# Attention inner loop: score products issued two units ahead, with PE and Vector step order rearranged to match

A Trainium2 kernel in raw Bass, reviewed for correctness before it was run.

## The reference

~~~python
import jax
import jax.numpy as jnp
from jax import lax
import numpy as np
D_MODEL = 1024
BATCH = 1
SEQ = 512
DEPTH = 2
GRID_W = 64
CTX_LEN = 256
HEAD_DIM = 64
FOURIER_GROUPS = 4
FOURIER_GROUP_DIM = 64
FOURIER_WIDTH = FOURIER_GROUPS * FOURIER_GROUP_DIM
RET_HEADS = 4
RET_DK = 64
RET_DV = 64
RET_QK_WIDTH = RET_HEADS * RET_DK
RET_WIDTH = RET_HEADS * RET_DV
RET_CHUNK = 128
ATT_HEADS = 8
ATT_KV_HEADS = 2
ATT_GROUP = ATT_HEADS // ATT_KV_HEADS
ATT_WIDTH = ATT_HEADS * HEAD_DIM
ATT_KV_WIDTH = ATT_KV_HEADS * HEAD_DIM
WINDOW = 128
ATT_BLOCK = 128
KEY_SPAN = ATT_BLOCK + 2 * WINDOW
D_MIX = FOURIER_WIDTH + RET_WIDTH + ATT_WIDTH
D_FF = 2816
N_MOD = 9
ROPE_BASE = 10000.0
ROPE_AXIS_PAIRS = HEAD_DIM // 4
NORM_EPS = 1e-6
NEG_INF = -1e30
IN_SIZES = (FOURIER_WIDTH, RET_QK_WIDTH, RET_QK_WIDTH, RET_WIDTH, RET_WIDTH, ATT_WIDTH, ATT_KV_WIDTH, ATT_KV_WIDTH)
IN_OFFSETS = tuple(int(o) for o in np.cumsum(IN_SIZES)[:-1])
D_IN = int(sum(IN_SIZES))
kernel_name = 'hybrid_fourier_retention_swa_macaron_dit'
def rms_norm(x, w):
    xf = x.astype(jnp.float32)
    y = xf * lax.rsqrt(jnp.mean(xf * xf, axis=-1, keepdims=True) + NORM_EPS) * w.astype(jnp.float32)
    return y.astype(x.dtype)
def modulate(h, shift, scale):
    return h * (1.0 + scale) + shift
def swiglu(h, w_in, w_out):
    gate, up = jnp.split(h @ w_in, 2, axis=-1)
    return (jax.nn.silu(gate) * up) @ w_out
def to_heads(t, n_heads):
    return t.reshape(t.shape[0], t.shape[1], n_heads, t.shape[2] // n_heads)
def axial_rope_angles(length):
    rows = length // GRID_W
    row = jnp.repeat(jnp.arange(rows, dtype=jnp.float32), GRID_W)
    col = jnp.tile(jnp.arange(GRID_W, dtype=jnp.float32), rows)
    inv_freq = ROPE_BASE ** (-jnp.arange(ROPE_AXIS_PAIRS, dtype=jnp.float32) / ROPE_AXIS_PAIRS)
    ang = jnp.stack([row[:, None] * inv_freq, col[:, None] * inv_freq], axis=1)
    return jnp.cos(ang), jnp.sin(ang)
def apply_axial_rope(x, cos, sin):
    b, l, h, d = x.shape
    xr = x.astype(jnp.float32).reshape(b, l, h, 2, 2, ROPE_AXIS_PAIRS)
    x1, x2 = xr[..., 0, :], xr[..., 1, :]
    cs, sn = cos[:, None], sin[:, None]
    out = jnp.stack([x1 * cs - x2 * sn, x2 * cs + x1 * sn], axis=-2)
    return out.reshape(b, l, h, d).astype(x.dtype)
def fourier_mix(u):
    b, l, _ = u.shape
    g = u.astype(jnp.float32).reshape(b, l, FOURIER_GROUPS, FOURIER_GROUP_DIM)
    y = jnp.fft.fft2(g, axes=(1, 3), norm='ortho').real
    return y.reshape(b, l, FOURIER_WIDTH).astype(u.dtype)
def retention_scan(q, k, v, log_gamma, state0):
    b, l, h, _ = q.shape
    dv = v.shape[-1]
    n = l // RET_CHUNK
    cl = RET_CHUNK
    def chunks(t):
        return t.reshape(b, n, cl, h, t.shape[-1]).transpose(1, 0, 3, 2, 4)
    qc, kc, vc = chunks(q), chunks(k), chunks(v)
    pos = jnp.arange(cl, dtype=jnp.float32)
    diff = pos[:, None] - pos[None, :]
    causal = diff >= 0
    intra_decay = jnp.where(causal[None], jnp.exp(jnp.where(causal, diff, 0.0)[None] * log_gamma[:, None, None]), 0.0)
    q_decay = jnp.exp((pos + 1.0)[None] * log_gamma[:, None])
    k_decay = jnp.exp((cl - 1.0 - pos)[None] * log_gamma[:, None])
    chunk_decay = jnp.exp(cl * log_gamma)
    scores = jnp.einsum('nbhik,nbhjk->nbhij', qc, kc) * intra_decay
    intra = jnp.einsum('nbhij,nbhjv->nbhiv', scores, vc)
    kv = jnp.einsum('nbhjk,hj,nbhjv->nbhkv', kc, k_decay, vc)
    def step(state, kv_chunk):
        return state * chunk_decay[None, :, None, None] + kv_chunk, state
    state_final, state_in = lax.scan(step, state0, kv)
    cross = jnp.einsum('nbhik,nbhkv->nbhiv', qc, state_in) * q_decay[None, None, :, :, None]
    out = (intra + cross).transpose(1, 0, 3, 2, 4).reshape(b, l, h, dv)
    return out, state_final
def bidirectional_retention(q_lat, k_lat, v_lat, q_ctx, k_ctx, v_ctx, log_gamma):
    f32 = jnp.float32
    scale = RET_DK ** -0.5
    q_lat, v_lat, q_ctx, v_ctx = q_lat.astype(f32), v_lat.astype(f32), q_ctx.astype(f32), v_ctx.astype(f32)
    k_lat = k_lat.astype(f32) * scale
    k_ctx = k_ctx.astype(f32) * scale
    state0 = jnp.zeros((q_lat.shape[0], RET_HEADS, RET_DK, RET_DV), f32)
    outs_lat = []
    outs_ctx = []
    for direction in range(2):
        if direction == 0:
            rev = lambda t: t
        else:
            rev = lambda t: jnp.flip(t, axis=1)
        o_c, s_c = retention_scan(rev(q_ctx), rev(k_ctx), rev(v_ctx), log_gamma[direction], state0)
        o_l, _ = retention_scan(rev(q_lat), rev(k_lat), rev(v_lat), log_gamma[direction], s_c)
        outs_ctx.append(rev(o_c))
        outs_lat.append(rev(o_l))
    return outs_lat[0] + outs_lat[1], outs_ctx[0] + outs_ctx[1]
def retention_output(o, gate, gn_w):
    b, l = o.shape[0], o.shape[1]
    mu = jnp.mean(o, axis=-1, keepdims=True)
    var = jnp.mean(jnp.square(o - mu), axis=-1, keepdims=True)
    on = ((o - mu) * lax.rsqrt(var + NORM_EPS)).reshape(b, l, RET_WIDTH) * gn_w.astype(jnp.float32)
    return (jax.nn.silu(gate.astype(jnp.float32)) * on).astype(gate.dtype)
def windowed_attention_latent(q, k, v, k_ctx, v_ctx, sink):
    b, s = q.shape[0], q.shape[1]
    nb = s // ATT_BLOCK
    f32 = jnp.float32
    qb = q.astype(f32).reshape(b, nb, ATT_BLOCK, ATT_KV_HEADS, ATT_GROUP, HEAD_DIM) * (HEAD_DIM ** -0.5)
    pad = ((0, 0), (WINDOW, WINDOW), (0, 0), (0, 0))
    kp = jnp.pad(k.astype(f32), pad)
    vp = jnp.pad(v.astype(f32), pad)
    block_start = jnp.arange(nb) * ATT_BLOCK
    key_idx = block_start[:, None] + jnp.arange(KEY_SPAN)[None, :]
    kw = kp[:, key_idx]
    vw = vp[:, key_idx]
    key_pos = key_idx - WINDOW
    q_pos = block_start[:, None] + jnp.arange(ATT_BLOCK)[None, :]
    rel = key_pos[:, None, :] - q_pos[:, :, None]
    valid = (jnp.abs(rel) <= WINDOW) & (key_pos[:, None, :] >= 0) & (key_pos[:, None, :] < s)
    s_loc = jnp.einsum('bnqhgd,bnkhd->bnhgqk', qb, kw)
    s_loc = jnp.where(valid[None, :, None, None], s_loc, NEG_INF)
    s_ctx = jnp.einsum('bnqhgd,bchd->bnhgqc', qb, k_ctx.astype(f32))
    sink_l = sink.astype(f32).reshape(1, 1, ATT_KV_HEADS, ATT_GROUP, 1, 1)
    m = jnp.maximum(jnp.maximum(s_loc.max(-1, keepdims=True), s_ctx.max(-1, keepdims=True)), sink_l)
    p_loc = jnp.exp(s_loc - m)
    p_ctx = jnp.exp(s_ctx - m)
    denom = p_loc.sum(-1, keepdims=True) + p_ctx.sum(-1, keepdims=True) + jnp.exp(sink_l - m)
    o = jnp.einsum('bnhgqk,bnkhd->bnqhgd', p_loc / denom, vw) + jnp.einsum('bnhgqc,bchd->bnqhgd', p_ctx / denom, v_ctx.astype(f32))
    return o.reshape(b, s, ATT_WIDTH).astype(q.dtype)
def context_attention(q, k, v, sink):
    b, l = q.shape[0], q.shape[1]
    f32 = jnp.float32
    qg = q.astype(f32).reshape(b, l, ATT_KV_HEADS, ATT_GROUP, HEAD_DIM) * (HEAD_DIM ** -0.5)
    sc = jnp.einsum('blhgd,bmhd->bhglm', qg, k.astype(f32))
    sink_l = sink.astype(f32).reshape(1, ATT_KV_HEADS, ATT_GROUP, 1, 1)
    m = jnp.maximum(sc.max(-1, keepdims=True), sink_l)
    p = jnp.exp(sc - m)
    denom = p.sum(-1, keepdims=True) + jnp.exp(sink_l - m)
    o = jnp.einsum('bhglm,bmhd->blhgd', p / denom, v.astype(f32))
    return o.reshape(b, l, ATT_WIDTH).astype(q.dtype)
def token_mix(h_lat, h_ctx, w_in, w_o, log_gamma, gn_w, sink, rope_cos, rope_sin, need_ctx_out):
    f_l, rq_l, rk_l, rv_l, rg_l, aq_l, ak_l, av_l = jnp.split(h_lat @ w_in, IN_OFFSETS, axis=-1)
    f_c, rq_c, rk_c, rv_c, rg_c, aq_c, ak_c, av_c = jnp.split(h_ctx @ w_in, IN_OFFSETS, axis=-1)
    rq_l = apply_axial_rope(to_heads(rq_l, RET_HEADS), rope_cos, rope_sin)
    rk_l = apply_axial_rope(to_heads(rk_l, RET_HEADS), rope_cos, rope_sin)
    ret_l, ret_c = bidirectional_retention(rq_l, rk_l, to_heads(rv_l, RET_HEADS), to_heads(rq_c, RET_HEADS), to_heads(rk_c, RET_HEADS), to_heads(rv_c, RET_HEADS), log_gamma)
    y_ret = retention_output(ret_l, rg_l, gn_w)
    aq_l = apply_axial_rope(to_heads(aq_l, ATT_HEADS), rope_cos, rope_sin)
    ak_l = apply_axial_rope(to_heads(ak_l, ATT_KV_HEADS), rope_cos, rope_sin)
    ak_c = to_heads(ak_c, ATT_KV_HEADS)
    av_c = to_heads(av_c, ATT_KV_HEADS)
    y_att = windowed_attention_latent(aq_l, ak_l, to_heads(av_l, ATT_KV_HEADS), ak_c, av_c, sink)
    y_f = fourier_mix(f_l)
    out_lat = jnp.concatenate([y_f, y_ret, y_att], axis=-1) @ w_o
    if not need_ctx_out:
        return out_lat, None
    y_c = jnp.concatenate([fourier_mix(f_c), retention_output(ret_c, rg_c, gn_w), context_attention(to_heads(aq_c, ATT_HEADS), ak_c, av_c, sink)], axis=-1)
    return out_lat, y_c @ w_o
def setup_inputs(seed: int = 0) -> dict:
    key = jax.random.key(seed)
    ks = jax.random.split(key, 16)
    nrm = jax.random.normal
    f32 = jnp.float32
    x = nrm(ks[0], (BATCH, SEQ, D_MODEL), f32)
    c = nrm(ks[1], (BATCH, D_MODEL), f32)
    ctx = nrm(ks[2], (BATCH, CTX_LEN, D_MODEL), f32)
    c_ctx = nrm(ks[3], (D_MODEL,), f32)
    norm_w = 1.0 + 0.05 * nrm(ks[4], (DEPTH, 3, D_MODEL), f32)
    w_ada = nrm(ks[5], (DEPTH, D_MODEL, N_MOD * D_MODEL), f32) * (0.5 * D_MODEL ** -0.5)
    b_ada = 0.02 * nrm(ks[6], (DEPTH, N_MOD * D_MODEL), f32)
    ffn_w_in = nrm(ks[7], (DEPTH, 2, D_MODEL, 2 * D_FF), f32) * (D_MODEL ** -0.5)
    ffn_w_out = nrm(ks[8], (DEPTH, 2, D_FF, D_MODEL), f32) * (D_FF ** -0.5)
    w_in = nrm(ks[9], (DEPTH, D_MODEL, D_IN), f32) * (D_MODEL ** -0.5)
    w_o = nrm(ks[10], (DEPTH, D_MIX, D_MODEL), f32) * (D_MIX ** -0.5)
    base_logit = jnp.asarray(np.log(2.0 ** (5.0 + np.arange(RET_HEADS)) - 1.0).astype(np.float32))
    ret_decay = base_logit[None, None, :] + 0.1 * nrm(ks[11], (DEPTH, 2, RET_HEADS), f32)
    ret_gn_w = 1.0 + 0.05 * nrm(ks[12], (DEPTH, RET_WIDTH), f32)
    attn_sink = 0.5 * nrm(ks[13], (DEPTH, ATT_HEADS), f32)
    final_norm_w = 1.0 + 0.05 * nrm(ks[14], (D_MODEL,), f32)
    return {'x': x, 'c': c, 'ctx': ctx, 'c_ctx': c_ctx, 'norm_w': norm_w, 'w_ada': w_ada, 'b_ada': b_ada,
            'ffn_w_in': ffn_w_in, 'ffn_w_out': ffn_w_out, 'w_in': w_in, 'w_o': w_o, 'ret_decay': ret_decay,
            'ret_gn_w': ret_gn_w, 'attn_sink': attn_sink, 'final_norm_w': final_norm_w}
def reference(x, c, ctx, c_ctx, norm_w, w_ada, b_ada, ffn_w_in, ffn_w_out, w_in, w_o, ret_decay, ret_gn_w, attn_sink, final_norm_w):
    rope_cos, rope_sin = axial_rope_angles(x.shape[1])
    cond_lat = jax.nn.silu(c)
    cond_ctx = jax.nn.silu(c_ctx)
    h = x
    hc = ctx
    for layer in range(DEPTH):
        need_ctx_out = layer < DEPTH - 1
        mod = (cond_lat @ w_ada[layer] + b_ada[layer]).reshape(x.shape[0], N_MOD, 1, D_MODEL)
        mod_c = (cond_ctx @ w_ada[layer] + b_ada[layer]).reshape(N_MOD, 1, D_MODEL)
        lm = [mod[:, i] for i in range(N_MOD)]
        cm = [mod_c[i] for i in range(N_MOD)]
        h = h + 0.5 * lm[2] * swiglu(modulate(rms_norm(h, norm_w[layer, 0]), lm[0], lm[1]), ffn_w_in[layer, 0], ffn_w_out[layer, 0])
        hc = hc + 0.5 * cm[2] * swiglu(modulate(rms_norm(hc, norm_w[layer, 0]), cm[0], cm[1]), ffn_w_in[layer, 0], ffn_w_out[layer, 0])
        y, yc = token_mix(modulate(rms_norm(h, norm_w[layer, 1]), lm[3], lm[4]),
                          modulate(rms_norm(hc, norm_w[layer, 1]), cm[3], cm[4]),
                          w_in[layer], w_o[layer], jax.nn.log_sigmoid(ret_decay[layer].astype(jnp.float32)),
                          ret_gn_w[layer], attn_sink[layer], rope_cos, rope_sin, need_ctx_out)
        h = h + lm[5] * y
        h = h + 0.5 * lm[8] * swiglu(modulate(rms_norm(h, norm_w[layer, 2]), lm[6], lm[7]), ffn_w_in[layer, 1], ffn_w_out[layer, 1])
        if need_ctx_out:
            hc = hc + cm[5] * yc
            hc = hc + 0.5 * cm[8] * swiglu(modulate(rms_norm(hc, norm_w[layer, 2]), cm[6], cm[7]), ffn_w_in[layer, 1], ffn_w_out[layer, 1])
    return rms_norm(h, final_norm_w)
_drawn_inputs = setup_inputs
def setup_inputs(seed=0):
    import zlib
    import numpy as np
    out = dict(_drawn_inputs(seed))
    spreads = {}
    factors = {'ret_gn_w': 8.0, 'attn_sink': 44.893}
    for name, (base, spread) in spreads.items():
        noise = np.random.default_rng([zlib.crc32(name.encode()), seed]).standard_normal(out[name].shape)
        drawn = base * np.exp(spread * noise) if base else spread * noise
        out[name] = jnp.asarray(drawn.astype(out[name].dtype))
    for name, factor in factors.items():
        out[name] = (out[name] * factor).astype(out[name].dtype)
    return out
~~~

## The kernel before

This version passed the check below.

Parts that the change does not touch are left out, as marked.

~~~python
import numpy as np
import concourse.bass as bass
from concourse import mybir
from contextlib import ExitStack
P = 128
D = 1024
KD = D // P
SEQ = 512
CTX = 256
TOK = SEQ + CTX
DEPTH = 2
DFF = 2816
HALF = DFF // P // 2
NMOD = 9
MT = NMOD * KD
HD = 64
RH = 4
AH = 8
EPS = 1e-6
NEG = -1e30
U_D = 896
WIN_TILES = 16
F_T, RQ_T, RK_T, RV_T, RG_T, AQ_T, AK_T, AV_T = 0, 2, 4, 6, 8, 10, 14, 15
ROPE_TILES = [2, 3, 4, 5, 10, 11, 12, 13, 14]
AQ_COL = 1280
KV_HEADS = 2
GROUP = AH // KV_HEADS
ADA_FIRST = 16
ADA_PAIRS = {(0, 0, 0): (16, 11, 1), (0, 0, 1): (40, 11, 1), (0, 1, 0): (64, 11, 1),
             (1, 0, 0): (88, 11, 3), (1, 0, 1): (116, 11, 3)}
def constants():
# ... lines 32 to 41 left out
    small = np.concatenate([
        ident, block, ident - block,
        np.block([[c64, z], [z, c64]]), np.block([[s64, z], [z, s64]]),
        np.tile(np.eye(32)[:, :2], (4, 1))], axis=1)
# ... lines 46 to 57 left out
def transformer(nc, x, c, ctx_in, c_ctx, norm_w, w_ada, b_ada, ffn_w_in, ffn_w_out, w_in, w_o,
                ret_decay, ret_gn_w, attn_sink, final_norm_w, dft, small, window, dist, rope, out):
    f32, f32r = mybir.dt.float32, mybir.dt.float32r
    ALU = mybir.AluOpType
    ACT = mybir.ActivationFunctionType
    AX = mybir.AxisListType
    ds = bass.ds
    ctx = ExitStack()
    with ctx:
        def sem(name):
            return ctx.enter_context(nc.semaphore(name))
# ... lines 69 to 72 left out
        slab = ctx.enter_context(nc.sbuf_tensor("slab", [P, total // 4], f32))
# ... lines 74 to 81 left out
        def sb(name, shape, dt=f32):
            return ctx.enter_context(nc.sbuf_tensor(name, shape, dt))
# ... lines 84 to 157 left out
        pg = [ctx.enter_context(nc.psum_tensor(f"pg{i}", [P, 1024], f32)) for i in range(2)]
        pn = ctx.enter_context(nc.psum_tensor("pn", [P, 1024], f32))
        p67 = ctx.enter_context(nc.psum_tensor("p67", [P, 1024], f32))
# ... lines 161 to 187 left out
        NS = 3 * DEPTH
# ... lines 189 to 305 left out
        RET_POST = 20
        def local_keys(n):
            if n >= SEQ // P:
                return 0, 0
# ... lines 310 to 315 left out
        def _(sp):
# ... lines 317 to 346 left out
            for i, (kind, l, m, hf, units, kt) in enumerate(phases):
# ... lines 348 to 364 left out
                if kind in ("in", "out"):
                    for a, e, b, layer in ada_runs(i, units // 2):
                        if i == 0 and a == 0:
# ... lines 368 to 373 left out
                            sp.dma_start(dist_sb[:, :], dist).then_inc(s_vec, 16)
                            sp.dma_start(sink[:, :], attn_sink.rearrange("l n -> (l n)").partition_broadcast(P)
                                         ).then_inc(s_vec, 16)
                            sp.dma_start(lg[:, :], ret_decay.rearrange("l d n -> (l d n)").partition_broadcast(P)
# ... lines 378 to 382 left out
                elif kind == "win":
                    for n in range(WIN_TILES):
# ... lines 385 to 390 left out
                        if AQ_T <= n < AK_T:
                            sp.wait_ge(s_w[n % 2], j0 + n // 2)
                            for v in range(KV_HEADS):
                                c0 = AQ_COL + (v * GROUP + n - AQ_T) * HD
                                src = w_in[l][:, c0:c0 + HD].rearrange("(k p) n -> p k n", p=P)
                                sp.dma_start(raw[:, n % 2, 0:KD, v * HD:(v + 1) * HD], src
# ... lines 397 to 418 left out
        def _(pool):
# ... lines 420 to 424 left out
            for l in range(DEPTH):
                tq = TOK if l < DEPTH - 1 else SEQ
                for hd in range(RH):
                    b = hd % 2
                    own, oth = slice(HD * b, HD * b + HD), slice(HD - HD * b, 2 * HD - HD * b)
                    k, q = z[own, RK_T + hd // 2, :], z[own, RQ_T + hd // 2, 0:tq]
                    pool.wait_ge(s_rh[l], hd + 1)
# ... lines 432 to 434 left out
                for v in range(KV_HEADS):
                    own = slice(HD * v, HD * v + HD)
                    pool.wait_ge(s_kh[l], 2 * v + 2)
                    for half in range(2):
                        low(ak_lo[v][HD * half:HD * half + HD, :], z[own, AK_T, :], ak_hi[v][own, :]
                            ).then_inc(s_kl[l], 1)
                for t in range(GROUP):
                    pool.wait_ge(s_qh[l], t + 1)
                    for v in range(KV_HEADS):
                        own, oth = slice(HD * v, HD * v + HD), slice(HD - HD * v, 2 * HD - HD * v)
                        st = aq_st[t % 2][v]
                        low(st[oth, 0:tq], z[own, AQ_T + t, 0:tq], st[own, 0:tq]).then_inc(s_ql[l], 1)
        @blk.tensor
        def _(pe):
            def split_product(s, kt, i, hi, lo, t, before):
                parts = [(0, SEQ)] + ([(SEQ, TOK)] if t == TOK else [])
                last = None
                for k in range(kt):
                    if before is not None:
                        before(k)
                    for n, (w, v) in enumerate(((whi, hi), (whi, lo), (wlo, hi))):
                        for p0, p1 in parts:
                            last = nc.tensor.matmul(pg[s][:, p0:p1], w[:, s, k], v[:, k, p0:p1],
                                                    start=(k == 0 and n == 0), stop=(k == kt - 1 and n == 2))
                last.then_inc(s_unit[s], 1)
# ... lines 460 to 482 left out
            for tt in range(TOK // P):
# ... lines 484 to 486 left out
                for k in range(KD):
                    last = nc.tensor.transpose(pg[tt % 2][:, k * P:(k + 1) * P], xtok[:, tt, k * P:(k + 1) * P],
                                               ident)
                last.then_inc(s_xT, 1)
# ... lines 491 to 512 left out
            def mix(i, l):
                nt = TOK // P if l < DEPTH - 1 else SEQ // P
                tq = nt * P
                for s in range(2):
                    pe.wait_ge(s_free[s], read_value(i, WIN_TILES // 2 - 1))
                pe.wait_ge(s_zr[l], len(ROPE_TILES))
                for tt in range(nt):
                    if tt >= 2:
# ... lines 521 to 528 left out
                for ft in range(2):
                    dst = (pn, pg[0])[ft]
                    for tt in range(nt):
                        for cs in range(2):
# ... lines 533 to 549 left out
                pe.wait_ge(s_y[l], 2)
                spare = [pg[1], pn]
                def free_slot(turn):
                    what, r = ret_turns[turn - 2]
# ... lines 554 to 574 left out
                def values(r):
                    hd, jt = ret_steps[r]
                    p0 = HD * (hd % 2)
                    pe.wait_ge(s_sd[l], r + 1)
                    o = (pg[0], p67)[hd // 2]
                    w = vret[:, jt, hd * HD:(hd + 1) * HD]
                    last = nc.tensor.matmul(o[p0:p0 + HD, 0:SEQ], w, sdec[:, r % 2, 0:SEQ],
# ... lines 582 to 586 left out
                for turn, (what, r) in enumerate(ret_turns):
                    if what == "variance":
                        if r == 1:
                            values(len(ret_steps) - 1)
                        variance(turn, r)
                    else:
# ... lines 593 to 597 left out
                pe.wait_ge(s_kl[l], 2 * KV_HEADS)
                def att_scores(q):
                    n, t, s = units[q]
                    lo, nk = local_keys(n)
                    if q >= 2:
                        pe.wait_ge(s_p[l], q - 1)
                    if q % pair_units(l) == 0:
                        pe.wait_ge(s_ql[l], KV_HEADS * (t + 1))
                    w = aq_st[t % 2][s][:, n * P:(n + 1) * P]
                    if nk:
                        c0 = SEQ - nk * P
                        sides = ([(c0, 0)] if n > 0 else []) + ([(SEQ - P, 1)] if n < SEQ // P - 1 else [])
                        for part_, (k, first_) in enumerate(((ak_hi, True), (ak_lo, False))):
                            nc.tensor.matmul(pg[q % 2][:, c0:SEQ], w, k[s][:, lo * P:(lo + nk) * P], start=first_,
                                             stop=False, skip_group_check=True)
                        for c, side in sides:
                            nc.tensor.matmul(pg[q % 2][:, c:c + P], ident_r[:, :], window_r[:, side], start=False,
                                             stop=(c, side) == sides[-1], skip_group_check=True)
                    nc.tensor.matmul(pg[q % 2][:, SEQ:TOK], w, ak_hi[s][:, SEQ:TOK], start=True, stop=False)
                    nc.tensor.matmul(pg[q % 2][:, SEQ:TOK], w, ak_lo[s][:, SEQ:TOK], start=False, stop=True
                                     ).then_inc(s_as[l], 1)
                def att_transpose(q):
                    n, t, s = units[q]
                    nk, nb = local_keys(n)[1], max(local_keys(n)[1], 1)
                    pe.wait_ge(s_p[l], q + 1)
                    if q >= 1:
                        pe.wait_ge(s_ptc[l], q)
                        pe.wait_ge(s_ptl[l], q)
                    for j in range(nk + 2):
                        dst = j * P if j < nb else 512 + (j - nb) * P
                        last = nc.tensor.transpose(pn[:, dst:dst + P], prob[:, q % 2, j * P:(j + 1) * P], ident)
                    last.then_inc(s_pt[l], 1)
                def att_values(q):
                    n, t, s = units[q]
                    lo, nk = local_keys(n)
                    if q == 0:
                        pe.wait_ge(s_y[l], 4)
                    pe.wait_ge(s_ptc[l], q + 1)
                    pe.wait_ge(s_ptl[l], q + 1)
                    if s == 0 and q >= 2:
                        pe.wait_ge(s_o[l], q // 2)
                    tiles = [lo + j for j in range(nk)] + [4, 5]
                    for j, kt in enumerate(tiles):
                        last = nc.tensor.matmul(pa[0][:, s * HD:(s + 1) * HD], probT[:, q % 2, j * P:(j + 1) * P],
                                                vatt[:, kt, s * HD:(s + 1) * HD],
                                                start=(j == 0), stop=(j == len(tiles) - 1))
                    last.then_inc(s_av[l], 1)
                def att_out(pr):
                    pe.wait_ge(s_o[l], pr + 1)
                    if pr:
                        pe.wait_ge(s_y[l], 4 + pr)
                    nc.tensor.transpose(pa[1][:, 0:P], otok[:, pr % 2], ident).then_inc(s_oT[l], 1)
                att_scores(0)
                for q in range(len(units) + 3):
                    if q + 1 < len(units):
                        att_scores(q + 1)
                    if 1 <= q <= len(units):
                        att_values(q - 1)
                    if q >= 3 and q % 2:
                        att_out((q - 3) // 2)
                    if q < len(units):
                        att_transpose(q)
            for i, (kind, l, m, hf, units, kt) in enumerate(phases):
                t = tokens(i)
                if kind == "in":
                    if hf == 0:
                        norm(m)
                    for a, e, b, _ in ada_runs(i, units // 2):
                        with pe.Fori(a, e) as f:
                            unit(i, 0, f, xhi, xlo, t, lambda k: pe.wait_ge(s_xn, KD * m + k + 1))
                            if b is not None:
                                ada_product(b, f)
                            unit(i, 1, f, xhi, xlo, t)
                            if b is not None:
                                ada_fold(b, f)
                elif kind == "out":
                    for a, e, b, _ in ada_runs(i, units // 2):
                        with pe.Fori(a, e) as j:
                            unit(i, 0, j, ahi, alo, t, lambda k: pe.wait_ge(s_a[m, hf], k + 1))
                            if b is not None:
                                ada_product(b, j)
                            unit(i, 1, j, ahi, alo, t)
                            if b is not None:
                                ada_fold(b, j)
                elif kind == "win":
                    norm(m)
                    runs, n = [], 0
                    while n < WIN_TILES:
                        e = n
                        while e < WIN_TILES and win_tokens(l, e) == win_tokens(l, n):
                            e += 2
                        runs.append((n // 2, e // 2, win_tokens(l, n)))
                        n = e
                    for b, e, tw in runs:
                        with pe.Fori(b, e) as j:
                            unit(i, 0, j, xhi, xlo, tw, lambda k: pe.wait_ge(s_xn, KD * m + k + 1))
                            unit(i, 1, j, xhi, xlo, tw)
                    mix(i, l)
                else:
                    pe.wait_ge(s_y[l], y_count(l))
                    with pe.Fori(0, units // 2) as j:
                        unit(i, 0, j, xhi, xlo, t)
                        unit(i, 1, j, xhi, xlo, t)
            for s in range(2):
                pe.wait_ge(s_free[s], h_value(NS, KD - 2))
            for tt in range(SEQ // P):
                if tt >= 2:
                    pe.wait_ge(s_fo, tt - 1)
                for k in range(KD):
                    last = nc.tensor.transpose(pg[tt % 2][:, k * P:(k + 1) * P], h[:, k, tt * P:(tt + 1) * P], ident)
                last.then_inc(s_fT, 1)
        @blk.scalar
        def _(act):
            chain = [0]
            def link(ins):
                chain[0] += 1
                ins.then_inc(s_ac, 1)
# ... lines 715 to 721 left out
            def square(m, k, s, value):
                t = norm_tokens(m)
                col = slice(k, k + 1) if isinstance(k, int) else ds(k, 1)
                act.wait_ge(s_free[s], value)
                act.wait_ge(s_acc, (KD + 2) * m + k + 1)
# ... lines 727 to 735 left out
            for tt in range(0, TOK // P, 2):
                act.wait_ge(s_xT, tt + 1)
                nc.scalar.copy(h[:, :, tt * P:(tt + 1) * P], pg[0][:, :].rearrange("p (k t) -> p k t", k=KD)
                               ).then_inc(s_xTr[0] if tt < 4 else s_free[0], 1)
            split_hi(0, 0, 0)
# ... lines 741 to 748 left out
            act.wait_ge(s_lgd, 1)
            link(nc.scalar.activation(lgt[:, 1], lgt[:, 0], ACT.Exp, scale=-1.0))
            nc.scalar.activation(lgt[:, 2], lgt[:, 1], ACT.Ln, bias=1.0).then_inc(s_lg, 1)
            def norm(m):
                t = norm_tokens(m)
                nc.scalar.preload_act_table_set("natural_log_exp_and_others")
                act.wait_ge(s_ss, m + 1)
                link(nc.scalar.activation(rstd[:, 0:t], pn[:, 0:t], ACT.Ln, bias=eps[:, :], scale=1.0 / D))
                nc.scalar.activation(rstd[:, 0:t], rstd[:, 0:t], ACT.Exp, scale=-0.5).then_inc(s_r, 1)
                act.wait_ge(s_coef, m + 1)
# ... lines 759 to 768 left out
            def mix(i, l):
                nt = TOK // P if l < DEPTH - 1 else SEQ // P
                tq = nt * P
                def ret_hi(hd):
                    b = hd % 2
                    own, oth = slice(HD * b, HD * b + HD), slice(HD - HD * b, 2 * HD - HD * b)
                    k, q = z[own, RK_T + hd // 2, :], z[own, RQ_T + hd // 2, 0:tq]
                    if hd >= 2:
# ... lines 777 to 786 left out
                def att_queries_hi(t):
                    for v in range(KV_HEADS):
                        own = slice(HD * v, HD * v + HD)
                        last = nc.scalar.copy(aq_st[t % 2][v][own, 0:tq], z[own, AQ_T + t, 0:tq])
                    last.then_inc(s_qh[l], 1)
                def squares(p):
                    act.wait_ge(s_pv[l], 2 * ret_blocks * (p + 1))
                    nc.scalar.activation(osq[:, p, 0:tq], (pg[0], p67)[p][:, 0:tq], ACT.Square).then_inc(s_osq[l], 1)
                def ret_rstd(p):
                    act.wait_ge(s_var[l], p + 1)
                    src = (pg[1], pn)[ret_turns.index(("variance", p)) % 2]
                    link(nc.scalar.activation(osq[:, p, 0:tq], src[:, 0:tq], ACT.Ln, bias=eps[:, :]))
                    nc.scalar.activation(osq[:, p, 0:tq], osq[:, p, 0:tq], ACT.Exp, scale=-0.5).then_inc(s_rr[l], 1)
                act.wait_ge(s_zr[l], len(ROPE_TILES))
                act.wait_ge(s_unit[1], pair0(i) + WIN_TILES // 2)
                nc.scalar.preload_act_table_set("natural_log_exp_and_others")
# ... lines 803 to 823 left out
                for ft in range(2):
                    act.wait_ge(s_f2[l], ft + 1)
                    nc.scalar.copy(xhi[:, ft, 0:tq], (pn, pg[0])[ft][:, 0:tq]).then_inc(s_yhi[l], 1)
                strip(0)
                strip(1)
# ... lines 829 to 838 left out
                units = att_units(l)
                for q in range(len(units) + 4):
                    if q < len(units):
                        n, t, s = units[q]
                        hd = l * AH + t + GROUP * s
                        w = (local_keys(n)[1] + 2) * P
                        act.wait_ge(s_nm[l], q + 1)
                        if t + 1 < GROUP and q % pair_units(l) == 2:
                            act.wait_ge(s_rl[l], 3 * RH)
                            act.wait_ge(s_as[l], q)
                            att_queries_hi(t + 1)
                        if q >= 2:
                            act.wait_ge(s_pt[l], q - 1)
                            act.wait_ge(s_den[l], q - 1)
                        nc.scalar.activation(esink[:, q % 2:q % 2 + 1], sink[:, hd:hd + 1], ACT.Exp,
                                             bias=negm[:, q % 2:q % 2 + 1])
                        nc.scalar.activation(prob[:, q % 2, 0:w], pg[q % 2][:, TOK - w:TOK], ACT.Exp,
                                             bias=negm[:, q % 2:q % 2 + 1], accum_out=den[:, q % 2:q % 2 + 1]
                                             ).then_inc(s_p[l], 1)
                    if 1 <= q <= len(units):
                        nk = local_keys(units[q - 1][0])[1]
                        nb = max(nk, 1)
                        act.wait_ge(s_pt[l], q)
                        if q >= 3:
# ... lines 863 to 870 left out
            for i, (kind, l, m, hf, units, kt) in enumerate(phases):
                t = tokens(i)
                j0 = pair0(i)
                more = i + 1 < len(phases)
                if kind in ("in", "win") and hf == 0:
                    norm(m)
                if kind == "in":
                    def step(f, nxt, jn, b):
                        act.wait_ge(s_unit[0], f + (j0 + 1))
                        if hf or not isinstance(f, int) or f:
                            if isinstance(f, int) and f == 0:
                                act.wait_ge(s_a[m, 0], HALF)
                            else:
                                act.wait_ge(s_a[m, hf], f)
                        nc.scalar.activation(gate[:, 0:t], pg[0][:, 0:t], ACT.Silu).then_inc(s_free[0], 1)
                        split_hi(nxt, 0, jn)
                        if b is not None:
# ... lines 888 to 896 left out
                elif kind in ("out", "wo"):
                    def step(j, nxt, jn, b):
                        for s in range(2):
                            if nxt < len(phases):
                                split_hi(nxt, s, jn)
                            if b is not None and s == 0:
# ... lines 903 to 909 left out
                else:
                    for n in range(WIN_TILES):
                        s, tw = n % 2, win_tokens(l, n)
                        act.wait_ge(s_unit[s], j0 + n // 2 + 1)
                        if RG_T <= n < AQ_T:
                            nc.scalar.activation(z[:, n, 0:tw], pg[s][:, 0:tw], ACT.Silu).then_inc(s_free[s], 1)
                        else:
                            scaled = RK_T <= n < RV_T or AQ_T <= n < AK_T
                            nc.scalar.mul(z[:, n, 0:tw], pg[s][:, 0:tw], HD ** -0.5 if scaled else 1.0
                                          ).then_inc(s_free[s], 1)
                        nxt, jn = (i, n // 2 + 1) if n + 2 < WIN_TILES else (i + 1, 0)
                        split_hi(nxt, s, jn)
                    mix(i, l)
            for tt in range(SEQ // P):
                act.wait_ge(s_fT, tt + 1)
                if tt >= 2:
                    act.wait_ge(s_fo, tt - 1)
                b = slice(tt % 2, tt % 2 + 1)
                link(nc.scalar.activation(junk[:, :], pg[tt % 2][:, :], ACT.Square, accum_out=fstat[:, b]))
                link(nc.scalar.activation(fstat[:, b], fstat[:, b], ACT.Ln, bias=eps[:, :], scale=1.0 / D))
                nc.scalar.activation(fstat[:, b], fstat[:, b], ACT.Exp, scale=-0.5).then_inc(s_fs, 1)
        @blk.vector
        def _(dve):
            chain = [0]
            def link(ins):
                chain[0] += 1
                ins.then_inc(s_dv, 1)
# ... lines 937 to 956 left out
            for tt in range(1, TOK // P, 2):
                dve.wait_ge(s_xT, tt + 1)
                nc.vector.tensor_copy(h[:, :, tt * P:(tt + 1) * P], pg[1][:, :].rearrange("p (k t) -> p k t", k=KD)
                                      ).then_inc(s_xTr[1] if tt < 4 else s_free[1], 1)
            split_lo(0, 0, 0)
# ... lines 962 to 969 left out
            dve.wait_ge(s_vec, 16 * 3)
            link(nc.vector.tensor_scalar(lgt[:, 1], lg[:, :], -1.0, None, ALU.mult))
            nc.vector.tensor_tensor(lgt[:, 0], lg[:, :], lgt[:, 1], ALU.max).then_inc(s_lgd, 1)
            dve.wait_ge(s_lg, 1)
            dve.wait_ge(s_lgd, 1)
            link(nc.vector.tensor_scalar(lgt[:, 0], lgt[:, 1], 1.0, -1.0, ALU.add, ALU.add))
            link(nc.vector.tensor_scalar(nlg[:, :], lgt[:, 0], 0.0, None, ALU.is_equal))
            link(nc.vector.tensor_tensor(lgt[:, 0], lgt[:, 0], nlg[:, :], ALU.add))
            link(nc.vector.tensor_tensor(lgt[:, 2], lgt[:, 2], nlg[:, :], ALU.add))
            link(nc.vector.reciprocal(lgt[:, 0], lgt[:, 0]))
            link(nc.vector.tensor_tensor(lgt[:, 2], lgt[:, 2], lgt[:, 0], ALU.mult))
            link(nc.vector.tensor_tensor(lgt[:, 2], lgt[:, 2], lgt[:, 1], ALU.mult))
            link(nc.vector.scalar_tensor_tensor(lg[:, :], lg[:, :], 0.0, lgt[:, 2], ALU.min, ALU.subtract))
            link(nc.vector.tensor_scalar(nlg[:, :], lg[:, :], -1.0, None, ALU.mult))
            link(nc.vector.tensor_scalar(lgb[:, 0], lg[:, :], float(CTX), None, ALU.mult))
            link(nc.vector.tensor_scalar(lgb[:, 1], lg[:, :], float(SEQ), None, ALU.mult))
            def read_mod(t, i):
                dve.wait_ge(s_fold, i + ((t - ADA_FIRST) // 2 + 1))
# ... lines 988 to 990 left out
            def coefficients(m):
                b = m // 3 * MT + (m % 3 * 3 + 1) * KD
                dve.wait_ge(s_mod, (b + KD) // 2)
                nc.vector.scalar_tensor_tensor(acol[:, :, :], mod[:, b:b + KD], 1.0,
                                               vecs[:, m * KD:(m + 1) * KD].unsqueeze(2).broadcast_to([P, KD, 2]),
                                               ALU.add, ALU.mult).then_inc(s_coef, 1)
            def gates(m):
                b = m // 3 * MT + (m % 3 * 3 + 2) * KD
                dve.wait_ge(s_mod, (b + KD) // 2)
                link(nc.vector.tensor_scalar(gcol[:, :, :], mod[:, b:b + KD], 1.0 if m % 3 == 1 else 0.5, None,
                                             ALU.mult))
            def norm(m):
                t = norm_tokens(m)
# ... lines 1004 to 1008 left out
                for k in range(KD):
                    nc.vector.tensor_tensor(tnorm[:, k % 2, 0:t], h[:, k, 0:t], rstd[:, 0:t], ALU.mult
                                            ).then_inc(s_t, 1)
                    if k:
                        low(k - 1)
                low(KD - 1)
            def add_branch(i, s, j, n):
                dve.wait_ge(s_unit[s], j + (pair0(i) + 1))
                t = tokens(i)
                col = slice(n, n + 1) if isinstance(n, int) else ds(n, 1)
                for v, (p0, p1) in enumerate([(0, SEQ)] + ([(SEQ, TOK)] if t == TOK else [])):
                    hv = h[:, col, p0:p1].rearrange("p o t -> p (o t)")
                    last = nc.vector.scalar_tensor_tensor(hv, pg[s][:, p0:p1], gcol[:, col, v:v + 1].rearrange(
                        "p o v -> p (o v)"), hv, ALU.mult, ALU.add)
                last.then_inc(s_free[s], 1)
            def y_low(l, k, src, p0, p1, hi_count):
                dve.wait_ge(s_yhi[l], hi_count)
                nc.vector.tensor_sub(xlo[:, k, p0:p1], src, xhi[:, k, p0:p1].bitcast(f32)).then_inc(s_y[l], 1)
            def mix(i, l):
                nt = TOK // P if l < DEPTH - 1 else SEQ // P
                tq = nt * P
                for tt in range(1, nt, 2):
                    dve.wait_ge(s_f1[l], tt + 1)
                    length = SEQ if tt < SEQ // P else CTX
                    nc.vector.tensor_scalar(pq[:, tt], pa[1], float((length * HD) ** -0.5), None, ALU.mult
                                            ).then_inc(s_pq[l][1], 1)
                for ft in range(2):
                    y_low(l, ft, (pn, pg[0])[ft][:, 0:tq], 0, tq, ft + 1)
                for tt in range(ret_blocks):
                    dve.wait_ge(s_vt[l], tt + 1)
                    nc.vector.tensor_copy(vret[:, tt], pa[tt % 2][:, 0:256])
                    nc.vector.tensor_copy(vatt[:, tt], pa[tt % 2][:, 256:384]).then_inc(s_v[l], 1)
                def strip_args(hd):
                    b = l * 2 * RH + hd
                    s = hd % 2
                    link(nc.vector.tensor_scalar(strips[:, s, 0:U_D], dist_sb[:, :], nlg[:, b + RH:b + RH + 1], None,
                                                 ALU.mult))
                    nc.vector.scalar_tensor_tensor(strips[:, s, 0:U_D], dist_sb[:, :], lg[:, b:b + 1],
                                                   strips[:, s, 0:U_D], ALU.mult, ALU.min).then_inc(s_st[l], 1)
                def strip_sum(hd):
                    s = hd % 2
                    dve.wait_ge(s_se[l], hd + 1)
                    nc.vector.tensor_tensor(strips[:, s, 384:512], strips[:, s, 384:512], ident, ALU.add)
                    nc.vector.tensor_tensor(strips[:, s, U_D:], strips[:, s, U_D:], strip_b[:, :], ALU.add
                                            ).then_inc(s_sr[l], 1)
                    dve.wait_ge(s_sr[l], hd + 1)
                def ret_post(p):
                    dve.wait_ge(s_rr[l], p + 1)
                    o = osq[:, p, 0:tq]
                    link(nc.vector.tensor_tensor(o, (pg[0], p67)[p][:, 0:tq], o, ALU.mult))
                    link(nc.vector.scalar_tensor_tensor(o, o, vecs[:, 64 + 2 * l + p:65 + 2 * l + p],
                                                        z[:, RG_T + p, 0:tq], ALU.mult, ALU.mult))
                    link(nc.vector.tensor_copy(xhi[:, 2 + p, 0:tq], o))
                    nc.vector.tensor_sub(xlo[:, 2 + p, 0:tq], o, xhi[:, 2 + p, 0:tq].bitcast(f32)).then_inc(s_y[l], 1)
                strip_args(0)
                strip_sum(0)
                strip_args(1)
                for hd in range(RH):
                    s = hd % 2
                    for jt in range(ret_blocks):
                        r = hd * ret_blocks + jt
                        src = (pg[1], pn)[ret_turns.index(("scores", r)) % 2]
                        dve.wait_ge(s_s[l], r + 1)
                        if r >= 2:
                            dve.wait_ge(s_pv[l], r - 1)
                        if jt < SEQ // P:
                            g = strips[:, s, 384 - jt * P:384 - jt * P + SEQ]
                        else:
                            c0 = U_D + P * (1 - (jt - 4))
                            g = strips[:, s, c0:c0 + SEQ]
                            if tq == TOK:
                                g0 = 384 - (jt - 4) * P
                                nc.vector.tensor_tensor(sdec[:, r % 2, SEQ:TOK], src[:, SEQ:TOK],
                                                        strips[:, s, g0:g0 + CTX], ALU.mult)
                        nc.vector.tensor_tensor(sdec[:, r % 2, 0:SEQ], src[:, 0:SEQ], g, ALU.mult
                                                ).then_inc(s_sd[l], 1)
                        if jt == 1 and hd + 1 < RH:
                            strip_sum(hd + 1)
                        if r == RET_POST:
                            ret_post(0)
                    if hd + 2 < RH:
                        dve.wait_ge(s_sd[l], ret_blocks * (hd + 1))
                        strip_args(hd + 2)
                ret_post(1)
                units = att_units(l)
                for q in range(len(units) + 4):
                    if q < len(units):
                        n, t, s = units[q]
                        hd = l * AH + t + GROUP * s
                        w = (local_keys(n)[1] + 2) * P
                        b = slice(q % 2, q % 2 + 1)
                        dve.wait_ge(s_as[l], q + 1)
                        link(nc.vector.reduce_max(mx[:, b], pg[q % 2][:, TOK - w:TOK], AX.X))
                        nc.vector.tensor_scalar(negm[:, b], mx[:, b], sink[:, hd:hd + 1], -1.0, ALU.max, ALU.mult
                                                ).then_inc(s_nm[l], 1)
                    if 1 <= q <= len(units):
                        n = units[q - 1][0]
                        nb = max(local_keys(n)[1], 1)
                        b = slice((q - 1) % 2, (q - 1) % 2 + 1)
                        dve.wait_ge(s_pt[l], q)
                        if q >= 3:
                            dve.wait_ge(s_av[l], q - 2)
                        nc.vector.tensor_copy(probT[:, (q - 1) % 2, 0:nb * P], pn[:, 0:nb * P]).then_inc(s_ptl[l], 1)
                        nc.vector.tensor_tensor(rden[:, b], den[:, b], esink[:, b], ALU.add).then_inc(s_den[l], 1)
                        dve.wait_ge(s_den[l], q)
                        link(nc.vector.reciprocal(rden[:, b], rden[:, b]))
                        if q % 2 == 0:
                            pr = q // 2 - 1
                            dve.wait_ge(s_av[l], q)
                            for s in range(2):
                                last = nc.vector.tensor_scalar(otok[:, pr % 2, s * HD:(s + 1) * HD],
                                                               pa[0][:, s * HD:(s + 1) * HD], rden[:, s:s + 1], None,
                                                               ALU.mult)
                            last.then_inc(s_o[l], 1)
                    if q >= 4 and q % 2 == 0:
                        pr = (q - 4) // 2
                        n, t, _ = units[2 * pr]
                        y_low(l, 4 + t, pa[1][:, 0:P], n * P, (n + 1) * P, 3 + pr)
            dve.wait_ge(s_fold0, 1)
            nc.vector.tensor_tensor(mod[:, 0:ADA_FIRST], pa[1][:, 0:2 * ADA_FIRST].rearrange("p (t v) -> p t v", v=2),
                                    bias[:, 0:ADA_FIRST].unsqueeze(2).broadcast_to([P, ADA_FIRST, 2]), ALU.add
                                    ).then_inc(s_mod, ADA_FIRST // 2)
            for i, (kind, l, m, hf, units, kt) in enumerate(phases):
                t = tokens(i)
                j0 = pair0(i)
                more = i + 1 < len(phases)
                if kind in ("in", "win") and hf == 0:
                    coefficients(m)
                    norm(m)
                if kind == "in":
                    def step(f, nxt, jn):
                        split_lo(nxt, 0, jn)
                        dve.wait_ge(s_unit[1], f + (j0 + 1))
                        dve.wait_ge(s_free[0], read_value(i, f))
                        col = slice(f, f + 1) if isinstance(f, int) else ds(f, 1)
                        hi = ahi[:, col, 0:t].rearrange("p o t -> p (o t)")
                        lo = alo[:, col, 0:t].rearrange("p o t -> p (o t)")
                        nc.vector.tensor_tensor(gate[:, 0:t], gate[:, 0:t], pg[1][:, 0:t], ALU.mult
                                                ).then_inc(s_free[1], 1)
                        dve.wait_ge(s_free[1], read_value(i, f))
# ... lines 1149 to 1187 left out
                else:
                    for n in range(WIN_TILES):
                        s = n % 2
                        if n in ROPE_TILES:
# ... lines 1192 to 1196 left out
                            zn = z[:, n, 0:SEQ]
                            link(nc.vector.stream_shuffle(swapped[:, :], zn, [(a + 16) % 32 for a in range(32)]))
                            link(nc.vector.tensor_tensor(zn, zn, rope_sb[:, 0], ALU.mult))
                            link(nc.vector.tensor_tensor(swapped[:, :], swapped[:, :], rope_sb[:, 1], ALU.mult))
                            nc.vector.tensor_tensor(zn, zn, swapped[:, :], ALU.add).then_inc(s_zr[l], 1)
                        nxt, jn = (i, n // 2 + 1) if n + 2 < WIN_TILES else (i + 1, 0)
# ... lines 1203 to 1205 left out
            for tt in range(SEQ // P):
                dve.wait_ge(s_fs, tt + 1)
                if tt >= 2:
                    dve.wait_ge(s_out[tt % 2], 16)
                nc.vector.scalar_tensor_tensor(osb[:, tt % 2], pg[tt % 2][:, :], fstat[:, tt % 2:tt % 2 + 1],
                                               wfin[:, :], ALU.mult, ALU.mult).then_inc(s_fo, 1)
INPUTS = ['x', 'c', 'ctx', 'c_ctx', 'norm_w', 'w_ada', 'b_ada', 'ffn_w_in', 'ffn_w_out', 'w_in', 'w_o',
          'ret_decay', 'ret_gn_w', 'attn_sink', 'final_norm_w']
def kernel(**inputs):
# ... lines 1215 to 1219 left out
    for name in INPUTS + list(tables):
        a = np.ascontiguousarray(inputs[name] if name in inputs else tables[name])
        arrays[f"in_{name}"] = a
        args.append(nc.dram_tensor(f"in_{name}", a.shape, mybir.dt.from_np(a.dtype), kind="ExternalInput").ap())
    shape = (1, SEQ, D)
    args.append(nc.dram_tensor("out_h", shape, mybir.dt.float32, kind="ExternalOutput").ap())
# ... lines 1226 to 1228 left out
~~~

## The change

The change deepens the software pipeline of the attention units in `mix`. The tensor engine issues scores for units 0 and 1 up front, then the scores of unit q+2 as soon as the exponentials of unit q have released their PSUM pair. It also places the probability transposes of unit q ahead of the value products of unit q-1. The vector engine takes its row maximum one unit earlier through a `negmax` helper, so the scalar engine finds `negm` ready and the exponentials need not wait behind the evacuation of the previous unit.

~~~diff
--- before.py
+++ after.py
@@ -647,17 +647,18 @@
                     if pr:
                         pe.wait_ge(s_y[l], 4 + pr)
                     nc.tensor.transpose(pa[1][:, 0:P], otok[:, pr % 2], ident).then_inc(s_oT[l], 1)
                 att_scores(0)
+                att_scores(1)
                 for q in range(len(units) + 3):
-                    if q + 1 < len(units):
-                        att_scores(q + 1)
+                    if q + 2 < len(units):
+                        att_scores(q + 2)
+                    if q < len(units):
+                        att_transpose(q)
                     if 1 <= q <= len(units):
                         att_values(q - 1)
                     if q >= 3 and q % 2:
                         att_out((q - 3) // 2)
-                    if q < len(units):
-                        att_transpose(q)
             for i, (kind, l, m, hf, units, kt) in enumerate(phases):
                 t = tokens(i)
                 if kind == "in":
                     if hf == 0:
@@ -1090,18 +1091,21 @@
                         dve.wait_ge(s_sd[l], ret_blocks * (hd + 1))
                         strip_args(hd + 2)
                 ret_post(1)
                 units = att_units(l)
+                def negmax(q):
+                    n, t, s = units[q]
+                    hd = l * AH + t + GROUP * s
+                    w = (local_keys(n)[1] + 2) * P
+                    b = slice(q % 2, q % 2 + 1)
+                    dve.wait_ge(s_as[l], q + 1)
+                    link(nc.vector.reduce_max(mx[:, b], pg[q % 2][:, TOK - w:TOK], AX.X))
+                    nc.vector.tensor_scalar(negm[:, b], mx[:, b], sink[:, hd:hd + 1], -1.0, ALU.max, ALU.mult
+                                            ).then_inc(s_nm[l], 1)
+                negmax(0)
                 for q in range(len(units) + 4):
-                    if q < len(units):
-                        n, t, s = units[q]
-                        hd = l * AH + t + GROUP * s
-                        w = (local_keys(n)[1] + 2) * P
-                        b = slice(q % 2, q % 2 + 1)
-                        dve.wait_ge(s_as[l], q + 1)
-                        link(nc.vector.reduce_max(mx[:, b], pg[q % 2][:, TOK - w:TOK], AX.X))
-                        nc.vector.tensor_scalar(negm[:, b], mx[:, b], sink[:, hd:hd + 1], -1.0, ALU.max, ALU.mult
-                                                ).then_inc(s_nm[l], 1)
+                    if q + 1 < len(units):
+                        negmax(q + 1)
                     if 1 <= q <= len(units):
                         n = units[q - 1][0]
                         nb = max(local_keys(n)[1], 1)
                         b = slice((q - 1) % 2, (q - 1) % 2 + 1)
~~~

## The check

The check is the build for the chip, then a run in the instruction-level simulator with its race detector on. The run must end, and the outputs must be finite and agree with the reference within bounds. The ways it can end:

A. it passes
B. a data race: two accesses to the same memory (SBUF, PSUM or DRAM) that nothing orders, a PSUM bank conflict among them
C. a semaphore race: a wait that different increments can meet, or an increment or clear that is not ordered with a wait and can change what the wait sees
D. deadlock or hang: instructions wait on each other for ever, whether the build finds the cycle, the simulator stops, or the run times out
E. NaN or inf turns up in an output or on the way
F. wrong values: finite, but they differ from the reference by more than the check allows
G. a read of memory that was never written or still holds another tile's data, or an access out of bounds
H. the build refuses the kernel: no space, an operand or instruction that the hardware rules do not allow, or a check of the builder such as low-precision accumulation
I. the chip stops the program with an error

## The review, before the run

Trip q means loop index q on each engine.

**Score PSUM, `pg[q % 2]`.** `att_scores(q + 2)` overwrites the pair that unit q used. Its guard is `if q >= 2: pe.wait_ge(s_p[l], q - 1)`, which for unit q+2 means s_p >= q+1, so the exponentials of unit q are complete. They waited for `s_nm` >= q+1, which follows `reduce_max` of unit q, so both readers are finished. While PE writes `pg[q % 2]`, DVE reads only `pg[(q+1) % 2]`, in other banks. The first two score calls come in the same order as before, so the handover from retention is unchanged.

**`negm` and `mx`, the least trusted place.** Two slots exist, and `negmax(q + 1)` now runs before DVE waits for the transposes of unit q-1. It overwrites the slot that ACT reads in unit q-1 for `esink` and `prob`. Its wait is `dve.wait_ge(s_as[l], q + 1)`, here s_as >= q+2, so scores of q+1 are done. PE issued those only after s_p >= q, which `prob` of q-1 signals, and `esink` precedes it on the same in-order engine. The slot is therefore free. The old `mx` read is covered by the same chain through `s_nm`.

**Transposes and `pn`.** `att_transpose(q)` still waits for s_p >= q+1, s_ptc >= q and s_ptl >= q, so both evacuations of unit q-1 precede the overwrite. Moving it before `att_values(q - 1)` shares no memory with that product.

**`probT`.** DVE fills slot (q-1)%2 after `dve.wait_ge(s_av[l], q - 2)`, so values of q-3 are done. Values of q-3 run at PE trip q-2, before transposes of q-1 at trip q-1. The order is kept and the wait can be met. ACT's copy has the same `if q >= 3` guard, with its body left out and unchanged.

**`prob`, `den`, `esink`.** ACT waits for s_pt >= q-1 and s_den >= q-1 before rewriting a slot. Neither wait changes meaning.

**`pa[0]`, `otok`, `pa[1]`.** Values with s = 0 wait for s_o >= q//2. `att_out` waits for `s_o` and s_y >= 4+pr. These calls keep their relative order.

**Deadlock.** The tightest wait is at an even DVE trip q: s_av >= q, met by values of q-1 at PE trip q. These now stand behind scores of q+2 and transposes of q.
- Both need `prob` of q. That needs s_nm >= q+1, given at DVE trip q-1, and s_den >= q-1, also from trip q-1.
- The transposes need s_ptl >= q, which DVE signals earlier in the same trip, before the s_av wait. They need s_ptc >= q from ACT trip q, which, besides `prob` of q, needs transposes of q-1 and, for q >= 3, the older values of q-3.

`negmax(q + 1)` needs scores of q+1 from PE trip q-1, which need `prob` of q-1. An `att_out` at PE trip q-2 needs DVE trip q-3. ACT's wait for the output transpose at even trip q is met at PE trip q-1. Every edge points back to an earlier step.

**Query buffers.** Scores at a group boundary need `s_ql`. ACT launches the next group's split at offset 2 of the current group. PE asks for it two units before the group ends, and a group holds at least four latent blocks times two heads. The split waits for s_as >= q, so the group that last used that buffer has finished. Pool follows through `s_qh`.

**Counts and edges.** Scores run for 0, 1 and then q+2 < len. `negmax` runs for 0 and then q+1 < len. Each unit is visited once, so `s_as` and `s_nm` totals are unchanged. Transposes, values and outputs keep their ranges. Each semaphore here still has the same single producer in unit order. The `link` count is unchanged.

**Python scope.** The code after the removed block reassigns `n`, `nb`, `b`, `s` and `t` before use. `hd` and `w` are not used there.

**Numerics, shapes, build.** Operands, slices, start flags and instruction forms are the same as before.

Chances: A 93%, B 2.5%, C 0.5%, D 2%, E 0.3%, F 1%, G 0.3%, H 0.3%, I 0.1%.

Forecast: A

## The result

The version failed with a data race.

~~~text
RaceCondition: Single-core race (core 0)
WRITE(rden) without proper synchronization with prior op READ(rden) which is DVE instruction #686, but this WRITE is only synchronized with DVE instructions through #685.
Prior Instruction I-10619 : DVE TensorScalarPtr wait:S[att_av0]>=46 out=[dt.float32@otok_94_set:[[256, 128], [1, 64]]] in=[dt.float32@p67_set:[[1024, 128], [1, 64]], dt.float32@rden_set:[[2, 128], [1, 1]]] op0=AluOpType.mult reverse0=False op1=AluOpType.bypass reverse1=False apply_transpose=False is_tensor_scalar_addr=False is_scalar_tensor_tensor=False is_tensor_tensor_scan=False negate_second_output=False 
Current Instruction I-10626 : DVE TensorTensor out=[dt.float32@rden_set:[[2, 128], [1, 1]]] in=[dt.float32@den_set:[[2, 128], [1, 1]], dt.float32@esink_set:[[2, 128], [1, 1]]] op=AluOpType.add  update:S[att_den_read0]++1
~~~

## The repair

A later version passed the same check. Against the failing version:

~~~diff
--- before.py
+++ after.py
@@ -1107,18 +1107,20 @@
                         negmax(q + 1)
                     if 1 <= q <= len(units):
                         n = units[q - 1][0]
                         nb = max(local_keys(n)[1], 1)
                         b = slice((q - 1) % 2, (q - 1) % 2 + 1)
                         dve.wait_ge(s_pt[l], q)
                         if q >= 3:
                             dve.wait_ge(s_av[l], q - 2)
                         nc.vector.tensor_copy(probT[:, (q - 1) % 2, 0:nb * P], pn[:, 0:nb * P]).then_inc(s_ptl[l], 1)
+                        if q >= 3:
+                            dve.wait_ge(s_o[l], (q - 1) // 2)
                         nc.vector.tensor_tensor(rden[:, b], den[:, b], esink[:, b], ALU.add).then_inc(s_den[l], 1)
                         dve.wait_ge(s_den[l], q)
                         link(nc.vector.reciprocal(rden[:, b], rden[:, b]))
                         if q % 2 == 0:
                             pr = q // 2 - 1
                             dve.wait_ge(s_av[l], q)
                             for s in range(2):
                                 last = nc.vector.tensor_scalar(otok[:, pr % 2, s * HD:(s + 1) * HD],
                                                                pa[0][:, s * HD:(s + 1) * HD], rden[:, s:s + 1], None,
~~~

## Why

The racing buffer is `rden`, two columns indexed by `b = slice((q - 1) % 2, (q - 1) % 2 + 1)`. On an even trip q, the Vector engine reads both columns in the two `otok` instructions (`rden[:, s:s + 1]` for s = 0, 1). On the next trip, which is odd, it overwrites column 0 with `nc.vector.tensor_tensor(rden[:, b], den[:, b], esink[:, b], ALU.add)`.

No line in that block waits for the `otok` reads before the overwrite. Before the change, the row maximum at the top of every trip below `len(units)` did so by accident. `link(nc.vector.reduce_max(...))` is followed at once by an instruction that reads `mx` and passes the race detector. So `link` must wait for its own instruction, though the lines after its `then_inc` are left out. Waiting for a later Vector instruction also orders all earlier ones on that engine, the `otok` reads among them.

The change moves that work one trip earlier: `negmax(0)` before the loop, then `if q + 1 < len(units): negmax(q + 1)`. On most trips a `negmax` still stands between the reads and the overwrite. On trip `len(units) - 1` there is none.

The message fits this by count. Layer 0 has 6 blocks, 4 group members and 2 key-value heads, so 48 units. The prior read carries `wait:S[att_av0]>=46`, which is `dve.wait_ge(s_av[l], q)` at q = 46. The next trip is 47, and 47 + 1 < 48 is false. Column (47 - 1) % 2 = 0 is then overwritten. "Through #685" fits the linked reciprocal of trip 46, the last Vector instruction known complete, just ahead of read #686.

The other waits between do not help:
- In trip 46, `y_low` waits for `s_yhi` of output pair 21, which rests on s_o >= 22.
- In trip 47, s_pt >= 47 needs the transposes of unit 46. Those need s_ptl >= 46, signalled in trip 46 before the `otok` instructions. s_av >= 45 is older still.
- The first PE waits for s_o >= 23 are in `att_values(46)` and `att_out(22)`, both in PE trip 47, after those transposes.

Trip 48 writes column 1, but trip 47's `dve.wait_ge(s_den[l], q)` and linked reciprocal already cover the older reads. By the same arithmetic layer 1, with 32 units, would race at trip 31 (not run: the check stopped in layer 0).

The repair adds `if q >= 3: dve.wait_ge(s_o[l], (q - 1) // 2)` directly before the overwrite. At q = 47 it requires 23. Trip 46 has pr = 22, and its `last.then_inc(s_o[l], 1)` is the 23rd increment. `last` is the s = 1 read, behind the s = 0 read in one in-order queue, so both reads are complete. At even q it requires q/2 - 1, the increment of trip q - 2. The awaited increment always comes from an earlier Vector trip and cannot hang.

This is a real cure: it names the dependency. Both added lines are that one wait. By the code it carries weight only on trip `len(units) - 1`; elsewhere the order already holds.

The reordered tensor-engine lines have no part in the fault. Under the old PE order trip 47 would have met no wait for s_o >= 23 either (a Vector-only change was not run).

## On a chip

Probably only the checker objects: the second `otok` instruction, the `y_low` subtraction and the `probT` copy all stand on the same in-order engine between the read and the overwrite. The Trainium skill's page "VectorE: DVE Perf Modes" reports stale data for a same-engine read-after-write with nothing between and none after one intervening op. It gives no measurement for this write-after-read, so harmlessness is not proven.

## The review in hindsight

The review never traced `rden`. Its paragraph on "`prob`, `den`, `esink`" covered the inputs of the sum, and the one on "`pa[0]`, `otok`, `pa[1]`" covered the other input of the scaling and its output. The two-column buffer between them was skipped.

The gap is under counts and edges: "`negmax` runs for 0 and then q+1 < len. Each unit is visited once", closed with "The `link` count is unchanged." These statements are true, but they weigh a linked instruction only by its count. Its position mattered too, because it fenced the Vector engine against its own earlier instructions.

Listing the Vector instructions of trip `len(units) - 1` would have shown it: no `negmax`, a `probT` copy, then the write of `rden[:, b]`, with the previous trip's `otok` reads unwaited. The review named `negm` and `mx` as least trusted and gave B 2.5%. Its arguments on PSUM, `negm` and deadlock are not contradicted by the run.

## What to carry to other kernels

When a self-waiting instruction is moved to another trip, ask which same-engine pairs its wait was ordering besides its own operands. Then walk the boundary trips, where the moved call's guard first turns false, and list what stands between each buffer's last read and its next write. Here the race detector treated a Vector read and a later Vector write of the same bytes as unordered because no wait covered the read, so check that each reuse of a slot waits, directly or through a later instruction, for the slot's last reader on every engine that reads it.
